# A change to a kernel

A Trainium2 kernel in Tile. Each change is traced through the code before it is run; then its result is given, and at the end why.

## The inputs

From the reference program:

~~~python
D_MODEL = 1024
BATCH = 1
SEQ = 512
DEPTH = 2
CHUNK = 64
Q_BLOCK = 128
N_MIXERS = 2
MEM_LEN = 256
MEM_WIDTH = D_MODEL // 4
MEM_HEADS = 4
MEM_HEAD_DIM = MEM_WIDTH // MEM_HEADS
TOKEN_WIDTH = D_MODEL - MEM_WIDTH
MIX_WIDTH = TOKEN_WIDTH + MEM_WIDTH
DIFF_HEAD_DIM = 64
DIFF_HEADS = TOKEN_WIDTH // (2 * DIFF_HEAD_DIM)
DIFF_PROJ = 3 * TOKEN_WIDTH + MEM_WIDTH
GLA_HEADS = 4
GLA_V_DIM = TOKEN_WIDTH // GLA_HEADS
GLA_K_DIM = GLA_V_DIM // 2
GLA_GATE_RANK = 16
GLA_GATE_TAU = 16.0
GLA_PROJ = 2 * GLA_HEADS * GLA_K_DIM + 2 * TOKEN_WIDTH + GLA_GATE_RANK + MEM_WIDTH
REL_BUCKETS = 32
REL_MAX_DIST = 128
D_FF = ((8 * D_MODEL // 3 + 127) // 128) * 128
CONV_WIDTH = 3
EPS = 1e-6
N_DIFF_LAYERS = (DEPTH + N_MIXERS - 1) // N_MIXERS
N_GLA_LAYERS = DEPTH // N_MIXERS
kernel_name = 'hybrid_diffattn_gla_memxattn_convffn'
_drawn_inputs = setup_inputs
def setup_inputs(seed: int = 0) -> dict:
    key = jax.random.key(seed)
    ks = jax.random.split(key, 21)
    f32 = jnp.float32
    def nrm(k, shape, scale):
        return jax.random.normal(k, shape, f32) * scale
    def gain(k, shape):
        return 1.0 + 0.05 * jax.random.normal(k, shape, f32)
    return {
        'x': nrm(ks[0], (BATCH, SEQ, D_MODEL), 1.0),
        'mem': nrm(ks[1], (BATCH, MEM_LEN, D_MODEL), 1.0),
        'rel_bias': nrm(ks[2], (REL_BUCKETS, DIFF_HEADS), 0.5),
        'attn_norm': gain(ks[3], (DEPTH, D_MODEL)),
        'ffn_norm': gain(ks[4], (DEPTH, D_MODEL)),
        'mem_norm': gain(ks[5], (DEPTH, D_MODEL)),
        'w_in_diff': nrm(ks[6], (N_DIFF_LAYERS, D_MODEL, DIFF_PROJ), D_MODEL ** -0.5),
        'diff_qk_norm': gain(ks[7], (N_DIFF_LAYERS, 2, DIFF_HEAD_DIM)),
        'diff_lambda': nrm(ks[8], (N_DIFF_LAYERS, 4, DIFF_HEAD_DIM), 0.1),
        'diff_out_norm': gain(ks[9], (N_DIFF_LAYERS, 2 * DIFF_HEAD_DIM)),
        'w_in_gla': nrm(ks[10], (N_GLA_LAYERS, D_MODEL, GLA_PROJ), D_MODEL ** -0.5),
        'gla_gate_w': nrm(ks[11], (N_GLA_LAYERS, GLA_GATE_RANK, GLA_HEADS * GLA_K_DIM), GLA_GATE_RANK ** -0.5),
        'gla_gate_b': nrm(ks[12], (N_GLA_LAYERS, GLA_HEADS * GLA_K_DIM), 0.1),
        'gla_out_norm': gain(ks[13], (N_GLA_LAYERS, GLA_V_DIM)),
        'w_mem_kv': nrm(ks[14], (DEPTH, D_MODEL, 2 * MEM_WIDTH), D_MODEL ** -0.5),
        'mem_qk_norm': gain(ks[15], (DEPTH, 2, MEM_HEAD_DIM)),
        'w_out': nrm(ks[16], (DEPTH, MIX_WIDTH, D_MODEL), MIX_WIDTH ** -0.5),
        'w_up': nrm(ks[17], (DEPTH, D_MODEL, 2 * D_FF), D_MODEL ** -0.5),
        'conv_w': nrm(ks[18], (DEPTH, CONV_WIDTH, 2 * D_FF), CONV_WIDTH ** -0.5),
        'conv_b': nrm(ks[19], (DEPTH, 2 * D_FF), 0.02),
        'w_down': nrm(ks[20], (DEPTH, D_FF, D_MODEL), D_FF ** -0.5),
    }
def setup_inputs(seed=0):
    import zlib
    import numpy as np
    out = dict(_drawn_inputs(seed))
    spreads = {}
    factors = {'mem_norm': 8.0,
     'gla_gate_b': 3.493,
     'gla_out_norm': 12.316,
     'mem_qk_norm': 8.0,
     'conv_b': 2.956}
    for name, (base, spread) in spreads.items():
        noise = np.random.default_rng([zlib.crc32(name.encode()), seed]).standard_normal(out[name].shape)
        drawn = base * np.exp(spread * noise) if base else spread * noise
        out[name] = __import__('jax').numpy.asarray(drawn.astype(out[name].dtype))
    for name, factor in factors.items():
        out[name] = (out[name] * factor).astype(out[name].dtype)
    return out
~~~

## The kernel

This version passes the check below. Parts that the changes do not touch are left out, as marked.

~~~python
import math
from bisect import bisect
from collections import deque
from contextlib import ExitStack
from itertools import cycle
import concourse.bass as bass
import concourse.tile as tile
from concourse import mybir
from concourse._compat import with_exitstack
F32 = mybir.dt.float32
F32R = mybir.dt.float32r
I32 = mybir.dt.int32
AF = mybir.ActivationFunctionType
ALU = mybir.AluOpType
AX = mybir.AxisListType
PSUM = bass.MemoryType.PSUM
DRAM = bass.MemoryType.DRAM
D = 1024
S = 512
KT = D // 128
NB = S // 128
MEM = 256
DFF = 2816
NJ = 2 * DFF // 128
EPS = 1e-6
LAM_INIT = 0.8 - 0.6 * math.exp(-0.3 * 0)
WTILE = 1024
HALVES = (4, 4, 3)
XS = 36
WB = 6
TOGETHER = (((0, 2), (0, 0)), ((0, 3),), ((0, 1), (1, 1)), ((1, 2), (1, 0)), ((1, 3),))
NT = 3 * len(TOGETHER)
VNAMES = ('v0', 'v0', 'v2')
SCRIPT = """
# ... lines 35 to 39 left out
    L4 P2 4.55 P3 1.62 V2 T3 2.27 T4
    L5 M6 s0 V3 b1 2.6 V4 1.3 T5 1.3
    L7 M8 3.5 T6 F0 3.64 b0
    V5 T7 8.42 V6 s1 N5 N4 F1
    L9 V7 P4 b2 4.45 T8 T9 s2 3.0
    L10 V8 3.55 X P5 q0
    L11 b3 V9 T10 4.2
# ... lines 47 to 50 left out
ORDER = (('v', 0), ('qk', 1), ('kv', 0), ('qk', 2), ('vm', 2), ('kv', 1))
GLA = ("""
# ... lines 53 to 71 left out
PASS = ([[(0, (0, 1, 2)), (1, (0, 1, 2)), (2, (0, 1, 2)), (3, (0, 1, 2))],
# ... lines 73 to 75 left out
def _pieces():
    plan = []
    def piece(key, name, i, ks, *ranges):
        plan.append((key, name, i, ks, ranges))
    for l in range(2):
# ... lines 81 to 89 left out
                elif key[0] == "vm":
                    p = key[1]
                    piece(key, w, 0, K8, (1536 + 256 * p, 1792 + 256 * p), (2304, 2560))
                else:
                    p = key[1]
                    piece(key, w, 0, K8, (1536 + 256 * p, 2048 + 256 * p))
        else:
            w = "w_in_gla"
            piece(("gm", 1), w, 0, K8, (2304, 2576))
            for c in range(5):
                piece(("g", c), w, 0, K8, (512 * c, min(512 * c + 512, 2304)))
        for i, part in enumerate(PASS[l]):
            for c, ks in part:
                piece(("o", l, i, c), "w_out", l, ks, (256 * c, 256 * c + 256))
        base = 0
        for nq in HALVES:
            for q in range(base, base + nq):
                ks = (6, 7, 4, 5, 0, 1, 2, 3) if q in SEVEN else K8
                piece(("ua", l, q), "w_up", l, ks, (256 * q, 256 * q + 256))
                piece(("ug", l, q), "w_up", l, K8, (DFF + 256 * q, DFF + 256 * q + 256))
            for c in range(4):
                whole = base + nq == sum(HALVES) and (l == 0 or c == 3)
                piece(("dw" if whole else "dn", l, base, c), "w_down", l, tuple(range(2 * base, 2 * base + 2 * nq)),
                      (256 * c, 256 * c + 256))
            base += nq
    return plan
def _blocks():
    out = []
    for key, name, i, ks, ranges in _pieces():
        w = sum(b - a for a, b in ranges)
        step = WTILE // w
        out.append([(name, i, ks[j:j + step], ranges, w) for j in range(0, len(ks), step)])
    return out
SEVEN = ()
SUMS_AT = {}
TURNS = ('mm', 'mm', 'sm', 'sm', 'lg', 'lg', 'tp', 'tp')
class Filler:
    def __init__(self):
        self.q = deque()
        self.credit = 0.0
    def add(self, cost, fn):
        self.q.append((cost, fn))
    def mark(self, name):
        self.q.append((0.0, name))
    def _pop(self):
        cost, fn = self.q.popleft()
        if isinstance(fn, str):
            return fn
        fn()
        self.credit -= cost
        return None
    def fill(self, us):
        self.credit = min(self.credit, 0.0) + us
        while self.q and (self.credit > 0 or isinstance(self.q[0][1], str)):
            self._pop()
    def need(self, name):
        if any(fn == name for _, fn in self.q):
            credit = self.credit
            while self._pop() != name:
                pass
            self.credit = credit
    def flush(self):
        while self.q:
            self._pop()
        self.credit = 0.0
@with_exitstack
def trunk(ctx, tc, head_d, x_t, mem_t, wpack, cols_a_d, cols_d, conv_d, gate_d, rel_bias, diff_lambda, consts, onehot, out):
    nc = tc.nc
    mm = nc.tensor.matmul
    V, A, G = nc.vector, nc.scalar, nc.gpsimd
    perm = ctx.enter_context(tc.tile_pool(name="perm", bufs=1))
    xs = ctx.enter_context(tc.tile_pool(name="xs", bufs=1))
    wp = ctx.enter_context(tc.tile_pool(name="wp", bufs=2))
    cp = ctx.enter_context(tc.tile_pool(name="cp", bufs=4))
    ps = ctx.enter_context(tc.tile_pool(name="ps", bufs=2, space=PSUM))
    dr = ctx.enter_context(tc.tile_pool(name="dr", bufs=1, space=DRAM))
    ctx.enter_context(tc.manual_schedule(engines={mybir.EngineType.PE}))
    def bank(tag):
        return ps.tile([128, 512], F32, name=f"ps_{tag}", tag=tag)
    def xtile():
        return xs.tile([128, S], F32, name="xt", tag="xs", bufs=XS)
    def split_tiles(pool=None, tag="xs", bufs=XS):
        pool = pool or xs
        return (pool.tile([128, S], F32R, name=tag + "h", tag=tag, bufs=bufs),
                pool.tile([128, S], F32R, name=tag + "l", tag=tag, bufs=bufs))
    def small(name, bufs=None):
        return cp.tile([128, 16], F32, name=name, tag=name, bufs=bufs)
    def blk(b, w=128):
        return slice(w * b, w * b + w)
    C = perm.tile([128, 536], F32, name="C")[:, :512]
    ident = C[:, 0:128]
    MP, MF = C[:, 128:256].bitcast(I32), C[:, 256:384].bitcast(I32)
    eps = perm.tile([128, 1], F32, name="eps")
    V.memset(eps, EPS)
    def transpose(dst, src):
        n = src.shape[0]
        nc.tensor.transpose(dst, src, ident[:n, :n])
    def tables(name):
        tc.keep_in_program_order(A.preload_act_table_set(name))
    def newton(v, y, t):
        V.tensor_mul(t, y, y)
        V.scalar_tensor_tensor(t, t, -0.5, v, op0=ALU.mult, op1=ALU.mult)
        V.scalar_tensor_tensor(y, t, 1.5, y, op0=ALU.add, op1=ALU.mult)
    def rsqrt(src, n, inv, on_dve=False, y=None, later=False):
        v, t = small("rs_v")[:, :n], small("rs_t")[:, :n]
        y = small("rs_y")[:, :n] if y is None else y
        V.tensor_scalar(v, src, inv, EPS, op0=ALU.mult, op1=ALU.add)
        if on_dve:
# ... lines 198 to 208 left out
    plan, blocks, made = _pieces(), _blocks(), []
    at = [0]
    def split_weights(c, raw, hi, lo, pin=False):
        ins = A.copy(hi[:, c], raw[:, c])
        if pin:
            tc.keep_in_program_order(ins)
        V.tensor_sub(lo[:, c], raw[:, c], hi[:, c].bitcast(F32))
    def raw_tile():
        return wp.tile([128, WTILE], F32, name="raw", tag="raw", bufs=3)
    def load_raw(raw, n):
        nc.sync.dma_start(raw[:, :n], wpack[at[0], :, :n])
        at[0] += 1
        return raw
    order = [(i, len(b[2]), b[4]) for i, piece in enumerate(blocks) for b in piece]
    first_of = [sum(len(q) for q in blocks[:i]) for i in range(len(blocks) + 1)]
    done, raw_q = [0], deque()
    def ahead():
        while len(raw_q) < 3 and done[0] + len(raw_q) < len(order):
            _, n, w = order[done[0] + len(raw_q)]
            raw_q.append(load_raw(raw_tile(), n * w))
    def combined(raw, n, plain):
        pairs = n // 2
        full = lambda t: t[:, :512 * pairs].rearrange("p (j i c) -> p j i c", j=pairs, i=4)
        (h0, l0), (h1, l1) = [tuple(wp.tile([128, WTILE], F32R, name=t, tag=t, bufs=WB) for t in ("whi", "wlo"))
                              for _ in range(2)]
        r, wsum, js = full(raw), sum_tile(), pairs - plain
        a12, a22, a11, a21 = (r[:, plain:, i] for i in range(4))
        sv = wsum[:, :512 * js].rearrange("p (i j c) -> p i j c", i=4, j=js)
# ... lines 237 to 258 left out
    def by_seven(i):
        key = plan[i][0]
        return key[0] == "dn" or key[0] == "ua" and key[2] in SEVEN
    def sum_tile():
        return sum_pool[0].tile([128, WTILE], F32, name="wsum", bufs=2)
    def make_block(raws=None):
        i, n, w = order[done[0]]
        if raws is None:
            ahead()
            raw = raw_q.popleft()
        else:
            raw = raws.pop(0)
        done[0] += 1
        while len(made) <= i:
            made.append([])
        if by_seven(i):
            made[i] += combined(raw, n, int(plan[i][0][0] == "ua" and not made[i]))
        else:
            hi, lo = (wp.tile([128, WTILE], F32R, name=t, tag=t, bufs=WB) for t in ("whi", "wlo"))
            split_weights(slice(0, n * w), raw, hi, lo, i == 2)
            made[i] += [(hi[:, blk(j, w)], lo[:, blk(j, w)]) for j in range(n)]
        if raws is None:
            ahead()
    used, sum_pool = [0], [None]
    def weights(key, by_block=False):
        i = used[0]
        assert plan[i][0] == key, (plan[i][0], key)
        limit = first_of[i] + WB if by_block else first_of[min(i + 2, len(plan))]
        while done[0] < min(max(limit, first_of[i + 1]), len(order)):
            make_block()
        used[0] += 1
        parts, made[i] = made[i], None
        return parts
    def freed(i, k):
        if k in [sum(len(b[2]) for b in blocks[i][:j + 1]) - 1 for j in range(len(blocks[i]))] and done[0] < len(order):
            make_block()
    def split(hi, lo, src, gain):
        A.activation(hi, src, AF.Copy, scale=gain)
        V.scalar_tensor_tensor(lo, src, gain, hi.bitcast(F32), op0=ALU.mult, op1=ALU.subtract)
    F = Filler()
    def gemm(sh, sl, nb, key, w, evac, hook=None, late=False, spare=False):
        got, open_ = [], {}
        piece = [q[0] for q in plan].index(key)
        def unit(b, k0, k1):
# ... lines 303 to 314 left out
            if k1 == KT:
                if hook is not None and b == 0:
                    hook()
                evac(b, open_.pop(b))
# ... lines 319 to 323 left out
    def product(p, parts, n, pairs, ids=None, total=None):
        ids = range(len(parts)) if ids is None else ids
        total = len(parts) if total is None else total
        first, last = (ids[0], ids[-1]) if len(ids) == total else (0, total - 1)
        for i in ids:
            (hi, lo), (bh, bl) = parts[i], pairs[i]
            mm(p, hi[:, blk(n)], bh, start=i == first, stop=False)
            mm(p, hi[:, blk(n)], bl, start=False, stop=False)
            mm(p, lo[:, blk(n)], bh, start=False, stop=i == last)
    xT = [None] * KT
    xh, xl = [None] * KT, [None] * KT
    xres = dr.tile([KT, 128, S], F32, name="xres")
    bias_d = dr.tile([6, 640], F32, name="bias_d")
    cols_a = perm.tile([128, 32], F32, name="cols_a")
    cols = perm.tile([128, 26], F32, name="cols")
    cv = [perm.tile([128, 4, NJ], F32, name=f"cv{l}") for l in range(2)]
    nlam = perm.tile([128, 1], F32, name="nlam")
    kmT = [None, perm.tile([128, 2, MEM], F32, name="kmT1")]
    vm = [None, perm.tile([128, 2, MEM], F32, name="vm1")]
    r_x = perm.tile([128, 3, 4], F32, name="r_x")
    r_mem = perm.tile([128, 2], F32, name="r_mem")
    def col(i, t=cols):
        return t[:, i:i + 1]
# ... lines 347 to 354 left out
    def group_norm(pool, y, nb, ng, d, on_dve=False, pin=False):
        ss = small("ss")
        for b in range(0, nb, 2):
            sq = xtile()[:, :2 * ng * d]
            A.activation(sq, y[:, b:b + 2].rearrange("p b n -> p (b n)"), AF.Square)
            ins = V.reduce_sum(ss[:, b * ng:(b + 2) * ng], sq.rearrange("p (g d) -> p g d", d=d), axis=AX.X)
            if pin and b == 0:
                tc.keep_in_program_order(ins)
        r = rsqrt(ss[:, :nb * ng], nb * ng, 1.0 / d, on_dve)
        yv = y.rearrange("p b (g d) -> p (b g) d", d=d)
        V.tensor_mul(yv, yv, r.unsqueeze(2).to_broadcast([128, nb * ng, d]))
    def bias_parts(rb, rs):
        V.tensor_copy(rs[:64, :6], rb)
        V.tensor_sub(rs[32:64, :6], rb[32:64], rs[32:64, :6].bitcast(F32))
    def bias_rows(rs, oh):
        out = []
        for tag, c in (("lg", slice(0, 512)), ("tp", slice(512, 640))):
            p = bank(tag)[:, :c.stop - c.start]
            mm(p, rs, oh[:, c], start=True, stop=True)
            out.append(p[:6])
        return out
    def lam(lv, lp):
        l2 = small("l2", 1)[:, :2]
        lv4 = lv.rearrange("p (a c b) -> p a c b", a=2, c=2)
        V.tensor_mul(lp, lv4[:, :, 0], lv4[:, :, 1])
        V.reduce_sum(l2, lp, axis=AX.X)
        A.activation(l2, l2, AF.Exp)
        V.scalar_tensor_tensor(nlam, l2[:, 1:2], -LAM_INIT, l2[:, 0:1], op0=ALU.add, op1=ALU.subtract)
# ... lines 383 to 385 left out
    def squares(src, acc):
        sq = xtile()
        A.activation(sq, src, AF.Square)
        if acc[0] is not None:
            V.tensor_add(sq, sq, acc[0])
        acc[0] = sq
    def token_rsqrt(tag, sq, nb, y, on_dve=False):
        p, ss = bank(tag), small("ss")[:, :nb]
        for b in range(nb):
            transpose(p[:, blk(b)], sq[:, blk(b)])
        V.reduce_sum(ss, p[:, :128 * nb].rearrange("p (b n) -> p b n", b=nb), axis=AX.X)
        return rsqrt(ss, nb, 1.0 / D, on_dve, y=y)
    def small_vectors():
        for c in (c_dq, c_mq(0), c_mq(1)):
            V.tensor_scalar_mul(c, c, 0.125)
        V.tensor_scalar_mul(c_do, c_do, 1.0 - LAM_INIT)
        for t in range(3):
            V.tensor_scalar_mul(c_go(t), c_go(t), 0.5)
        lam(lv, xtile()[:, 0:128].rearrange("p (a b) -> p a b", a=2))
    E = mybir.EngineType
    load = nc.sync.dma_start
    with tc.tile_pool(name="ini", bufs=1) as ip, tc.manual_schedule(engines={E.Activation, E.DVE, E.Pool, E.SP}):
        rb = ip.tile([64, 6], F32, name="rb")
        rs = ip.tile([128, 128], F32R, name="rs")
        oh_raw = ip.tile([64, 640], F32, name="oh_raw")
        oh = ip.tile([128, 640], F32R, name="oh")
# ... lines 412 to 418 left out
        raws = [ip.tile([128, WTILE], F32, name=f"raw{i}") for i in range(4)]
        for t in (blk(0, S // 2), blk(1, S // 2)):
            A.dma_start(raws[0][:, t], wpack[0, :, t])
        head = ip.tile([128, 32 + S], F32, name="head")
# ... lines 423 to 429 left out
        load(cols_a, cols_a_d)
        at[0] = 4
        load(ident, consts[:, 0:128])
        for i in range(2):
# ... lines 434 to 442 left out
        def operands(k):
            if k % 2 == 0:
                split_w[0] = [wp.tile([128, WTILE], F32R, name=n, tag=n, bufs=WB) for n in ("whi", "wlo")]
            c = blk(k % 2, S)
            hi, lo = split_w[0]
            xh[k], xl[k] = split_tiles()
            if k == 0:
                for t in (blk(0, S // 2), blk(1, S // 2)):
                    V.tensor_copy(hi[:, t], raws[0][:, t])
                V.tensor_sub(lo[:, c], raws[0][:, c], hi[:, c].bitcast(F32))
                for t in (blk(0, S // 2), blk(1, S // 2)):
                    split(xh[0][:, t], xl[0][:, t], xT[0][:, t], col(0, head))
            else:
                split(xh[k], xl[k], xT[k], col(k, head))
                split_weights(c, raws[k // 2], hi, lo)
            parts.append((hi[:, c], lo[:, c]))
            squares(xT[k], acc)
        operands(0)
        for k in range(KT):
# ... lines 462 to 479 left out
            terms = (xh[k], hi), (xh[k], lo), (xl[k], hi)
            full, left, right = slice(0, S), blk(0, S // 2), blk(1, S // 2)
            todo = [(b, i, full) for b in range(NB) for i in range(3)]
            if k == 0:
                todo = [(0, 0, left), (1, 0, left), (0, 0, right), (1, 0, right)] + sorted(
                    [u for u in todo if u[:2] not in ((0, 0), (1, 0))], key=lambda u: u[1])
            for b, i, t in todo:
                xp, w = terms[i]
                mm(first[b][:, t], xp[:, blk(b)], w[:, t], start=k == 0 and i == 0 and t is not right,
                   stop=k == KT - 1 and i == 2)
    for c in range(2):
# ... lines 491 to 497 left out
    def mem_squares():
        for i in range(4):
            squares(memT[i], mem_acc)
        sq = mem_acc[0]
        V.tensor_add(sq[:, 0:256], sq[:, 0:256], sq[:, 256:512])
# ... lines 503 to 505 left out
        def operands(ks=range(KT)):
            if l == 0 and km[0] is None:
                mem_squares()
            if km[0] is None:
                km[0] = xtile().rearrange("p (b n) -> p b n", b=2)
            for k in ks:
                if k % 2 == 0:
                    mh, ml = split_tiles()
                c = blk(k % 2, 256)
                hs[k], ls[k] = mh[:, c], ml[:, c]
                split(hs[k], ls[k], memT[k // 2][:, c], c_mem(l, k))
        def ev(b, p):
            A.activation(km[0][:, b], p[:, :256], AF.Copy, scale=r_mem[:, b:b + 1])
            A.activation(vm[l][:, b], p[:, 256:], AF.Copy, scale=r_mem[:, b:b + 1])
        def keys(tag="lg"):
            F.need(f"kv{l}")
            p = bank(tag)
            for hp in range(2):
                for b in range(2):
                    transpose(p[:, 256 * hp + 128 * b:256 * hp + 128 * b + 128], km[0][:, b, blk(hp)])
            A.activation(kmT[l].rearrange("p a b -> p (a b)"), p, AF.Copy, scale=c_mk(l))
# ... lines 527 to 531 left out
        def __init__(self, pool, l, qm, mix, on_dve):
            self.pool, self.l, self.qm, self.mix, self.on_dve = pool, l, qm, mix, on_dve
            self.live = {}
        def norm(self):
            group_norm(self.pool, self.qm, NB, 4, 64, self.on_dve, self.l == 1)
        def queries(self):
            self.qT = [xtile() for _ in range(2)]
            for hp in range(2):
                p = bank("tp")
                for b in range(NB):
                    transpose(p[:, blk(b)], self.qm[:, b, blk(hp)])
                A.activation(self.qT[hp], p, AF.Copy, scale=c_mq(self.l))
        def logits(self, *blocks):
            banks = [(bank(tag), bank(tag)) for _, tag in zip(blocks, ("lg", "sm") if self.l else ("lg", "tp"))]
            for b, pl in zip(blocks, banks):
                for hp in range(2):
                    for j in range(2):
                        hh = blk(j, 64)
                        mm(pl[j][:, blk(hp, 256)], self.qT[hp][hh, blk(b)], kmT[self.l][hh, hp], start=True, stop=True)
            for b, pl in zip(blocks, banks):
                self.softmax(b, pl)
# ... lines 553 to 566 left out
        def turn(self, u, tag="tp"):
            pe = self.live[u]
            pt = bank(tag)
            for t in range(4):
                transpose(pt[:, blk(t)], pe[:, blk(t)])
            pT = xtile()
            (V.tensor_copy if self.l or u % 2 == 0 else A.copy)(pT, pt)
            self.live[u] = pT
# ... lines 575 to 590 left out
    def do(script, doing):
        for what in script.split():
            if what[0].isdigit():
                F.fill(float(what))
            else:
                doing[what[0]](int(what[1:] or 0))
    def diff_layer(pool, mix, acc):
        r = r_x[:, 0]
        qm = pool.tile([128, NB, MEM], F32, name="qm", bufs=1)
        kmT[0] = pool.tile([128, 2, MEM], F32, name="kmT0", bufs=1)
        vm[0] = pool.tile([128, 2, MEM], F32, name="vm0", bufs=1)
        vm1 = pool.tile([128, NB, 256], F32, name="v0", bufs=1)
        vv = pool.tile([128, NB, 512], F32, name="vv", bufs=1)
        vs = [vv[:, :, 0:256], vv[:, :, 256:512], vm1]
        qk = {}
        def halves(d0, d1):
            def ev(b, p):
                A.activation(d0[:, b], p[:, :256], AF.Copy, scale=r[:, b:b + 1])
                A.activation(d1[:, b], p[:, 256:], AF.Copy, scale=r[:, b:b + 1])
            return ev
        def project_qk(pr):
            qk[pr] = (pool.tile([128, NB, 256], F32, name="qs", bufs=1),
                      pool.tile([128, NB, 256], F32, name="ks", bufs=1))
            gemm(xh, xl, NB, ("qk", pr), 512, halves(*qk[pr]))
            F.mark(f"qk{pr}")
        heads, pairs, scales = {}, {}, {}
        def norms(pr, i):
            F.need(f"qk{pr}")
            group_norm(pool, qk[pr][i], NB, 4, 64)
        def prepare(h):
            pr, j = divmod(h, 2)
            t2 = []
            for src, g, nm in zip(qk[pr], (c_dq, c_dk), ("qT", "kT")):
                dst = pool.tile([128, S], F32, name=nm, bufs=3)
# ... lines 625 to 632 left out
        live = {}
        def members(t):
            pr, s = divmod(t, len(TOGETHER))
            out, at = [], 0
            for j, i in TOGETHER[s]:
                out.append((2 * pr + j, i, 4 * j + i, at))
                at += 128 * (i + 1)
            return pr, out, at
        def bias(h):
            bt = heads[h]["bt"] = pool.tile([128, S], F32, name="bt", bufs=2)
            src = bass.AP(tensor=bias_d.tensor, offset=bias_d[h].offset + 1, ap=[[1, 128], [1, 512]])
            nc.sync.dma_start(bt, src)
            G.memset(bt[0:64, 0:64], -1e30)
        def logits(t, tag="lg"):
            pr, group, _ = members(t)
            P = pairs[pr]
# ... lines 649 to 681 left out
        def turn(t):
            _, _, n = members(t)
            pt = bank("tp")
            for c in range(0, n, 128):
                transpose(pt[:, c:c + 128], live[t][:, c:c + 128])
            wT = xtile()
            A.copy(wT[:, :n], pt[:, :n])
            live[t] = wT
        def values(t):
            pr, group, _ = members(t)
            wT = live.pop(t)
            for h, i, _, at in group:
                H = heads[h]
# ... lines 695 to 700 left out
                H["left"] -= 1
                if H["left"] == 0:
                    output(h, pairs[pr]["s2"][:, 0, 4 * H["j"]:4 * H["j"] + NB])
        def output(h, s0):
# ... lines 705 to 711 left out
            def scale():
                close()
                V.tensor_mul(rs, rs, y)
                o = heads[h]["o"] = pool.tile([128, NB, 128], F32, name="o", bufs=2)
                V.tensor_mul(o, po.rearrange("p (b d) -> p b d", d=128),
                                     rs.unsqueeze(2).to_broadcast([128, NB, 128]))
            scales[h] = scale
        def finish(h):
            p = bank("tp")
            for b in range(NB):
                transpose(p[:, blk(b)], heads[h]["o"][:, b])
            mh, ml = split_tiles()
            split(mh, ml, p, c_do)
            mix[h] = (mh, ml)
        qk[0] = (pool.tile([128, NB, 256], F32, name="qs", bufs=1),
                 pool.tile([128, NB, 256], F32, name="ks", bufs=1))
# ... lines 728 to 734 left out
        for key in ORDER:
# ... lines 736 to 739 left out
            elif key[0] == "vm":
                gemm(xh, xl, NB, key, 512, halves(vs[key[1]], qm))
                F.mark(f"v{key[1]}")
            else:
# ... lines 744 to 759 left out
    def gla_layer(pool, mix, acc):
        r = r_x[:, 2]
        qm = pool.tile([128, NB, MEM], F32, name="qm", bufs=1)
        q = pool.tile([128, NB, 384], F32, name="q", bufs=1)
        k = pool.tile([128, NB, 384], F32, name="k", bufs=1)
        v = pool.tile([128, NB, 768], F32, name="gv", bufs=1)
        rr = pool.tile([128, NB, 768], F32, name="rr", bufs=1)
        gl = xtile().rearrange("p (b n) -> p b n", b=NB)
        G.memset(gl, 0.0)
        gl3, gw3 = split_tiles()
        gl3, gw3 = gl3[:96], gw3[:96, :384]
        rq, rh = small("rq", 2), small("rh", 1)
        def scales():
            token_rsqrt("sm", acc[0], NB, r_x[:, 2], True)
            V.tensor_scalar_mul(rq[:, :NB], r, 96.0 ** -0.5)
            V.tensor_scalar_mul(rh[:, :NB], r, 0.5)
        def copy(dst, src, b, sc=r):
            A.activation(dst, src, AF.Copy, scale=sc[:, b:b + 1])
        def ev_gl(b, p):
            copy(gl[:, b, :16], p[:, :16], b)
            copy(qm[:, b], p[:, 16:], b)
        def ev_r(b, p, off, w):
            th = xtile()[:, :w]
            d = rr[:, b, off:off + w]
            A.activation(th, p, AF.Tanh, scale=rh[:, b:b + 1])
            copy(d, p, b)
            V.scalar_tensor_tensor(d, th, 1.0, d, op0=ALU.add, op1=ALU.mult)
        def ev0(b, p):
            copy(q[:, b], p[:, :384], b, rq)
            copy(k[:, b, :128], p[:, 384:], b)
        def ev1(b, p):
            copy(k[:, b, 128:], p[:, :256], b)
            copy(v[:, b, :256], p[:, 256:], b)
# ... lines 793 to 809 left out
        def turn_gate(i):
            p = bank("tp")
            for b in range(NB):
                transpose(p[:, blk(b)], gl[:, b])
            A.copy(gl3[0:16], p[:16])
            A.copy(gl3[64:80], p[:16])
            V.tensor_sub(gl3[32:48], p[:16], gl3[0:16].bitcast(F32))
# ... lines 817 to 820 left out
        def decay_sums(h):
            pz = bank(("lg", "sm")[h % 2])
            mm(pz[:96], gw3[:, blk(h, 96)], gl3, start=True, stop=True)
            t, la = xtile()[:96], xtile()[:96]
            A.activation(t, pz[:96], AF.Abs)
            A.activation(t, t, AF.Exp, scale=-1.0)
            A.activation(t, t, AF.Ln, bias=1.0)
            V.scalar_tensor_tensor(la, pz[:96], 0.0, t, op0=ALU.min, op1=ALU.subtract)
            sums[h] = pool.tile([96, S], F32, name=f"gs{h}", bufs=1)
            V.tensor_tensor_scan(sums[h], keep, la, 0.0, op0=ALU.mult, op1=ALU.add)
# ... lines 831 to 854 left out
        def products(h):
# ... lines 856 to 862 left out
            x = qx[h] = pool.tile([96, NB, 192], F32, name="qx", bufs=2)
# ... lines 864 to 870 left out
        def scores(h):
            pp = bank("lg")
            for b in range(NB):
                mm(pp[:, blk(b)], ke[:, blk(b)], qi[:, blk(b)], start=True, stop=True)
            V.copy_predicated(sv, MF.unsqueeze(1).to_broadcast([128, NB, 128]),
                              pp.rearrange("p (b n) -> p b n", b=NB))
        def past_scores(h, b2):
            pp = bank("lg")
            for b in (2 * b2, 2 * b2 + 1):
                mm(pp[:, blk(b % 2, 192)], ki[:, blk(b)], qx[h][:, b], start=True, stop=True)
            pv = pp[:, :384].rearrange("p (b c n) -> p b c n", b=2, c=3)
            V.copy_predicated(
                sv[:, 2 * b2:2 * b2 + 2].rearrange("p b (c n) -> p b c n", c=2),
                MP.rearrange("p (c n) -> p c n", c=2).unsqueeze(1).to_broadcast([128, 2, 2, 64]), pv[:, :, 0:3:2])
            A.copy(sv[0:64, 2 * b2:2 * b2 + 2, 64:128], pv[0:64, :, 1])
        def turn_keys(h):
            pt = bank("tp")
            for b in range(3):
                transpose(pt[:, blk(b, 96)], ed[:, blk(b)])
            kd[h] = pool.tile([128, 3, 96], F32, name="kd", bufs=1)
            A.copy(kd[h].rearrange("p b d -> p (b d)"), pt[:, :288])
        state = {}
        def states(h, b2):
            if h:
                F.need("v")
            p = bank("lg")
            bs = (0, 1) if b2 == 0 else (2,)
            for b in bs:
                mm(p[:96, blk(b % 2, 192)], kd[h][:, b], v[:, b, blk(h, 192)], start=True, stop=True)
            for b in bs:
                sl = p[:96, blk(b % 2, 192)]
                sn = pool.tile([96, 192], F32, name="st", bufs=4)
# ... lines 903 to 907 left out
        def outputs(h, b2):
            hv = blk(h, 192)
            if b2 == 0:
                o_[h] = pool.tile([128, NB, 192], F32, name="go", bufs=2)
            po = bank("sm")
            for b in (2 * b2, 2 * b2 + 1):
                oc = blk(b % 2, 192)
                mm(po[:, oc], s[:, blk(b)], v[:, b, hv], start=True, stop=b == 0)
                if b:
                    mm(po[:, oc], qx[h][:, b, 0:128], state[b - 1], start=False, stop=True)
            A.copy(o_[h][:, 2 * b2:2 * b2 + 2].rearrange("p b d -> p (b d)"), po[:, :384])
        rn = {}
        def norm(h):
            ss = small("ss")[:, :NB]
            for b in range(0, NB, 2):
                sq = xtile()[:, :384]
                A.activation(sq, o_[h][:, b:b + 2].rearrange("p b n -> p (b n)"), AF.Square)
                V.reduce_sum(ss[:, b:b + 2], sq.rearrange("p (g d) -> p g d", d=192), axis=AX.X)
            rn[h] = rsqrt(ss, NB, 1.0 / 192, True, y=small("rs0")[:, :NB])
        def gate(h):
            F.need(f"r{h // 2}")
            for b in range(NB):
                hv = rr[:, b, blk(h, 192)]
                V.scalar_tensor_tensor(hv, o_[h][:, b], rn[h][:, b:b + 1], hv, op0=ALU.mult, op1=ALU.mult)
        def finish(t):
            p = bank("tp")
            for b in range(NB):
                transpose(p[:, blk(b)], rr[:, b, blk(t)])
            mh, ml = split_tiles()
            split(mh, ml, p, c_go(t % 3))
            mix[t] = (mh, ml)
# ... lines 939 to 945 left out
    def load_x(src):
        for k in range(KT):
            xT[k] = xtile()
            nc.sync.dma_start(xT[k], src[k])
    def update(n, p, gain, acc):
        V.tensor_add(xT[n], xT[n], p)
        if gain is None:
            return
        xh[n], xl[n] = split_tiles()
        split(xh[n], xl[n], xT[n], gain(n))
        squares(xT[n], acc)
    def out_proj(l, mix, part, acc, late=None):
        got, kk = {}, dict(PASS[l][part])
        turns = cycle(("mm", "mm", "sm", "sm") if late is not None else ("mm", "sm") if acc else ("mm",))
        def unit(n, i):
            c, ks = n // 2, kk[n // 2]
            if i == 0:
                if c not in got:
                    got[c] = weights(("o", l, part, c))
                got["p", n] = bank(next(turns))
            p = got["p", n]
            product(p, got[c], n % 2, [mix[k] for k in ks], (i,))
            if i == len(ks) - 1:
                update(n, p, None if acc is None else (lambda k: c_ffn(l, k)), acc)
        def give(units):
            for u in units:
                F.add(0.65, lambda u=u: unit(*u))
        units = [(2 * c + n, i) for c, ks in PASS[l][part] for n in range(2) for i in range(len(ks))]
        if late is None:
            return give(units)
        early = [u for u in units if u[0] < 4 and kk[u[0] // 2][u[1]] != late]
        if l == 0:
            early.sort(key=lambda u: u[1] >= 2)
        give([u for u in early if u[0] < 3])
        return lambda: give([u for u in early if u[0] == 3] + [u for u in units if u not in early])
    gate_raw = [None]
    def ffn(pool, l, acc):
        rB = pool.tile([128, S], F32, name="rB", bufs=1)
# ... lines 984 to 986 left out
        live = done[0] - first_of[used[0]]
        left, right = blk(0, 256), blk(1, 256)
        def take(n):
            nb[0] += n
            return [bank(TURNS[i % 8]) for i in range(nb[0] - n, nb[0])]
        def refill():
            nonlocal live
            while done[0] < min(len(order), first_of[min(used[0] + 2, len(plan))]) and live + sizes[done[0]] <= WB:
                live += sizes[done[0]]
                make_block()
        def begin(key):
            nonlocal live
            assert plan[used[0]][0] == key, (plan[used[0]][0], key)
            used[0] += 1
            refill()
            return used[0] - 1
        def whole_piece(i):
            nonlocal live
            while done[0] < first_of[i + 1]:
                live += sizes[done[0]]
                make_block()
            assert live <= WB
            return made[i]
        def release(i, n, all_of_it=False):
            nonlocal live
            live -= n
            if all_of_it:
                made[i] = None
            refill()
        def ctile():
            return pool.tile([128, S], F32, name="cvo", bufs=6)
        def up(i, n):
            p, = take(1)
            product(p, whole_piece(i), n, tokens)
            if n == 1:
                release(i, 2, True)
            return p
        def up_by_seven(i):
            b, seen = take(4), set()
            where = [(2, left), (0, left), (0, right), (1, left), (3, right), (2, right), (3, left)]
            for m, ks in enumerate(((6, 7), (4, 5), (0, 1), (2, 3))):
                while len(made) <= i or len(made[i]) <= m:
                    refill()
                part = made[i][m]
# ... lines 1031 to 1033 left out
                else:
                    for r in steps:
                        c, h = where[r]
                        (hi, lo), (vh, vl) = part[r], sums_of[ks][r]
                        for t, (w, v) in enumerate(((hi, vh), (hi, vl), (lo, vh))):
                            mm(b[c][:, h], w, v, start=c > 1 and c not in seen, stop=m == 3 and t == 2 and r in (2, 5, 6, 3))
                            seen.add(c)
                if m % 2:
                    release(i, 2, m == 3)
            u, w = ctile(), ctile()
            A.copy(u[:, left], b[2][:, left])
            V.tensor_add(w[:, right], u[:, left], b[2][:, right])
            V.tensor_add(u[:, right], w[:, right], b[3][:, right])
            V.tensor_add(w[:, left], w[:, right], b[3][:, left])
            V.tensor_add(w[:, right], u[:, right], b[3][:, left])
            V.tensor_add(b[0], b[0], u)
            V.tensor_add(b[1], b[1], w)
            return b[:2]
        def conv(p, j):
            V.tensor_mul(p, p, rB)
            c = ctile()
            A.activation(c, p, AF.Identity, scale=cv[l][:, 2, j:j + 1], bias=cv[l][:, 3, j:j + 1])
            V.scalar_tensor_tensor(c[:, 1:], p[:, :S - 1], cv[l][:, 1, j:j + 1], c[:, 1:], op0=ALU.mult, op1=ALU.add)
            V.scalar_tensor_tensor(c[:, 2:], p[:, :S - 2], cv[l][:, 0, j:j + 1], c[:, 2:], op0=ALU.mult, op1=ALU.add)
            return c
        def row_scales(sq):
            p = bank("tp")
            (one, _), (hi, lo) = split_tiles(), split_tiles()
            G.memset(one[:, :128].bitcast(F32), 1.0)
            A.copy(hi, sq)
            V.tensor_sub(lo, sq, hi.bitcast(F32))
            mm(p, one[:, :128], hi, start=True, stop=False)
            mm(p, one[:, :128], lo, start=False, stop=True)
            v, t = xtile(), xtile()
            A.activation(rB, p, AF.Ln, scale=1.0 / D, bias=eps)
            V.tensor_scalar(v, p, 1.0 / D, EPS, op0=ALU.mult, op1=ALU.add)
            A.activation(rB, rB, AF.Exp, scale=-0.5)
            newton(v, rB, t)
        def mid_tile():
            return xs.tile([128, S], F32R, name="mid", tag="xs", bufs=XS)
        def parts_of(t, hi, lo):
            A.copy(hi, t)
            V.tensor_sub(lo, t, hi.bitcast(F32))
        def combine(b2, b1, bh, bl, fh, fl, E, parts):
            t = sum_tile()
            q = [blk(i, 256) for i in range(4)]
            E.tensor_sub(t[:, q[0]], b1[:, right], b1[:, left])
            E.tensor_sub(t[:, q[1]], b2[:, right], t[:, q[0]])
            E.tensor_sub(t[:, q[2]], b2[:, right], b1[:, right])
            E.tensor_sub(t[:, q[3]], b2[:, left], t[:, q[1]])
            parts(t)
            return q
        def operands(h, lo, bh, bl, fh, fl):
            two = lambda hi, lw, c: (hi[:, c], lw[:, c])
            return [(fh, fl), two(bh, bl, left), two(bh, bl, right), (h[3], lo[3]), (h[0], lo[0]), (h[1], lo[1]),
                    (h[2], lo[2])]
        def mid_sums(c2, ops, E):
            h, lo = (pool.tile([128, 2 * S], F32R, name="mid2", bufs=8) for _ in range(2))
            def parts(t):
                for c in ((blk(0, S), blk(1, S)) if E is V else (blk(0, 2 * S),)):
                    parts_of(t[:, c], h[:, c], lo[:, c])
            q = combine(*c2, *ops, E, parts)
            return operands([h[:, c] for c in q], [lo[:, c] for c in q], *ops)
        def scaled(k):
            t = ctile()
            A.activation(t, xT[k], AF.Copy, scale=c_ffn(l, k))
            return t
        def token_sums(ks):
            (bh, bl), (fh, fl) = (tokens[k] for k in ks)
            tiles = [split_tiles() for _ in range(2)]
            def parts(t):
                for i, (hi, lo) in enumerate(tiles):
                    parts_of(t[:, blk(i, S)], hi, lo)
            combine(scaled(ks[0]), scaled(ks[1]), None, None, None, None, G, parts)
            h, lo = ([t[i][:, c] for t in tiles for c in (left, right)] for i in range(2))
            sums_of[ks] = operands(h, lo, bh, bl, fh[:, left], fl[:, left])
        place = [(2, left), (0, left), (0, right), (1, left), (1, right), (2, right), (3, left)]
        steps, close = (1, 2, 0, 5, 4, 6, 3), {2: 0, 5: 2, 6: 3, 3: 1}
        def down(base, nq, mids, pairs, last, acc2):
            first = used[0]
            whole = [plan[first + c][0][0] == "dw" for c in range(4)]
            banks, seen = {}, [set() for _ in range(4)]
            def start(c):
                begin(("dw" if whole[c] else "dn", l, base, c))
                banks[c] = take(2 if whole[c] else 4)
            def emitted(c, m):
                if m == nq - 1 or m % 2:
                    release(first + c, 1 if whole[c] else 2, m == nq - 1)
            def seven(c, m, some=steps):
                while len(made) <= first + c or len(made[first + c]) <= m:
                    refill()
                for i in some:
                    b, h = place[i]
                    (hi, lo), (bh, bl) = made[first + c][m][i], mids[m][i]
                    for t, (w, v) in enumerate(((hi, bh), (hi, bl), (lo, bh))):
                        mm(banks[c][b][:, h], w, v, start=b not in seen[c], stop=m == nq - 1 and t == 2 and i in close)
                        seen[c].add(b)
                if some[-1] != steps[-1]:
                    return
                emitted(c, m)
                if m == nq - 1:
                    decode(c)
            def decode(c):
                b, x1, x2, u, y = banks[c], xT[2 * c], xT[2 * c + 1], ctile(), ctile()[:, left]
                A.copy(u[:, left], b[2][:, left])
                V.tensor_add(x1, x1, b[0])
                V.tensor_add(y, u[:, left], b[2][:, right])
                V.tensor_add(u[:, right], y, b[1][:, right])
                V.tensor_add(y, y, b[3][:, left])
                V.tensor_add(x2, x2, b[1])
                V.tensor_add(x1, x1, u)
# ... lines 1145 to 1149 left out
            def eight(c, n, m0, m1, total=nq):
                parts = whole_piece(first + c)
                product(banks[c][n], parts, n, pairs, range(2 * m0, 2 * m1), 2 * total)
# ... lines 1153 to 1175 left out
            if whole[3]:
# ... lines 1177 to 1181 left out
                V.tensor_add(xT[7], xT[7], banks[3][1])
                for t, p, queue in zip((left, right), take(2), (nc.sync, nc.scalar)):
                    p = p[:, :S // 2]
                    parts = made[first + 3]
# ... lines 1186 to 1188 left out
        base, acc2 = 0, None
        for part, nq in enumerate(HALVES):
            mids, pairs = [], []
            last = part == len(HALVES) - 1
            for q in range(base, base + nq):
                a, c2, ops, ca = begin(("ua", l, q)), [], [], None
                if q in SEVEN:
                    ca = [conv(p, 2 * q + n) for n, p in enumerate(up_by_seven(a))]
                g = None
                for n in range(2):
                    ua = None if ca else up(a, n)
                    if g is None:
                        g = begin(("ug", l, q))
                    ug = up(g, n)
# ... lines 1203 to 1210 left out
                    if n == 0 or last:
                        ops += [mid_tile(), mid_tile()]
                        parts_of(cn, *ops[-2:])
                        pairs.append(ops[-2:])
                    else:
                        m = mid_tile()
                        ops += [m[:, left], m[:, right]]
                        parts_of(cn[:, left], *ops[-2:])
                    if 2 * q + n in SUMS_AT:
                        token_sums(SUMS_AT[2 * q + n])
                if last:
                    ops[2:] = [t[:, left] for t in ops[2:]]
                if not last or l == 1:
                    mids.append(mid_sums(c2, ops, V if end else G))
            acc2 = [None]
            if last and l == 0:
                tables("natural_log_exp_and_others")
                gw = gate_raw[0] = ctile()[:96, :384]
                G.memset(gw, 0.0)
                for b in range(3):
# ... lines 1231 to 1235 left out
    for l in range(2):
        with tc.tile_pool(name=f"at{l}", bufs=2) as pool:
# ... lines 1238 to 1241 left out
            else:
                gla_layer(pool, mix, sums)
                out_proj(1, mix, len(PASS[1]) - 1, acc)
                F.flush()
        with tc.tile_pool(name=f"ff{l}", bufs=2) as pool:
# ... lines 1247 to 1250 left out
    same = (i[:, None] // 64) == (i[None, :] // 64)
# ... lines 1252 to 1262 left out
def kernel(**inputs):
# ... lines 1264 to 1271 left out
    def wide(a, n):
        return a.reshape(n, 128).T
    blocks = [b for piece in _blocks() for b in piece]
    wpack = np.zeros((len(blocks), 128, WTILE), np.float32)
    for i, (name, l, ks, ranges, w) in enumerate(blocks):
        t = f[name][l].reshape(-1, 128, f[name].shape[-1])[list(ks)]
        t = np.concatenate([t[:, :, a:b] for a, b in ranges], axis=-1)
        wpack[i, :, :len(ks) * w] = t.transpose(1, 0, 2).reshape(128, -1)
    go = f["gla_out_norm"][0]
    two = lambda a: np.concatenate([a, a], axis=-1).reshape(-1, 128).T
# ... lines 1282 to 1299 left out
    for name, a in layouts.items():
        a = np.ascontiguousarray(a)
        arrays[f"in_{name}_dram"] = a
        args.append(nc.dram_tensor(f"in_{name}_dram", a.shape, mybir.dt.from_np(a.dtype),
                                   kind="ExternalInput").ap())
    args.append(nc.dram_tensor("out_0_dram", (KT, 128, S), F32, kind="ExternalOutput").ap())
# ... lines 1306 to 1310 left out
~~~

## The check

Each version is built for the chip and then run in the instruction-level simulator with its race detector on. The run must end, and the outputs must be finite and agree with the reference within bounds. A version can fail by a data race, a semaphore race, a deadlock, NaN or inf, wrong values, a read of memory that it has not written, or a refusal by the build. The simulator fills memory that was never written with NaN and refuses most reads of bytes that still belong to an earlier tile. Tile gives a tile its slot at its first write; tiles of one tag take their slots in the order in which the code first writes them, while other ready work may be reordered; a deadlock over slots is found when the kernel is built. The race detector takes semaphore waits and drains, with what follows from them, as order. Queue order serves between TensorE's matmuls and transposes, except in the row-tile case below; on another engine it does not order a compute instruction's write after an earlier compute instruction's read, whatever the distance. It also counts as data races, when nothing orders them, two engines on one PSUM bank and 32-partition quadrant, reads included; two matmuls from different row tiles of one tiling mode into one bank and quadrant; and two Pool instructions in which different Q7 cores both read or both write the same 16 partitions, the cores being counted from each operand's start partition. A wait on an engine's compute instruction covers its earlier compute instructions. Most reads of SBUF or PSUM bytes last written under another tensor's name are refused, padding included.

## Change 1, to the kernel above

~~~diff
--- before.py
+++ after.py
@@ -120,8 +120,8 @@
         step = WTILE // w
         out.append([(name, i, ks[j:j + step], ranges, w) for j in range(0, len(ks), step)])
     return out
-SEVEN = ()
-SUMS_AT = {}
+SEVEN = (4,5,6,7,8,9)
+SUMS_AT = {5:(4,5),6:(0,1),7:(2,3)}
 TURNS = ('mm', 'mm', 'sm', 'sm', 'lg', 'lg', 'tp', 'tp')
 class Filler:
     def __init__(self):
@@ -1075,12 +1075,13 @@
             A.copy(hi, t)
             V.tensor_sub(lo, t, hi.bitcast(F32))
         def combine(b2, b1, bh, bl, fh, fl, E, parts):
-            t = sum_tile()
+            t = [ctile(), ctile()] if E is V else [sum_tile()]
             q = [blk(i, 256) for i in range(4)]
-            E.tensor_sub(t[:, q[0]], b1[:, right], b1[:, left])
-            E.tensor_sub(t[:, q[1]], b2[:, right], t[:, q[0]])
-            E.tensor_sub(t[:, q[2]], b2[:, right], b1[:, right])
-            E.tensor_sub(t[:, q[3]], b2[:, left], t[:, q[1]])
+            at = lambda i: t[i // 2][:, q[i % 2]] if E is V else t[0][:, q[i]]
+            E.tensor_sub(at(0), b1[:, right], b1[:, left])
+            E.tensor_sub(at(1), b2[:, right], at(0))
+            E.tensor_sub(at(2), b2[:, right], b1[:, right])
+            E.tensor_sub(at(3), b2[:, left], at(1))
             parts(t)
             return q
         def operands(h, lo, bh, bl, fh, fl):
@@ -1090,8 +1091,9 @@
         def mid_sums(c2, ops, E):
             h, lo = (pool.tile([128, 2 * S], F32R, name="mid2", bufs=8) for _ in range(2))
             def parts(t):
-                for c in ((blk(0, S), blk(1, S)) if E is V else (blk(0, 2 * S),)):
-                    parts_of(t[:, c], h[:, c], lo[:, c])
+                for i, x in enumerate(t):
+                    c = blk(i, 2 * S // len(t))
+                    parts_of(x, h[:, c], lo[:, c])
             q = combine(*c2, *ops, E, parts)
             return operands([h[:, c] for c in q], [lo[:, c] for c in q], *ops)
         def scaled(k):
@@ -1100,10 +1102,10 @@
             return t
         def token_sums(ks):
             (bh, bl), (fh, fl) = (tokens[k] for k in ks)
-            tiles = [split_tiles() for _ in range(2)]
+            tiles = [split_tiles(pool, "vs", 6) for _ in range(2)]
             def parts(t):
                 for i, (hi, lo) in enumerate(tiles):
-                    parts_of(t[:, blk(i, S)], hi, lo)
+                    parts_of(t[0][:, blk(i, S)], hi, lo)
             combine(scaled(ks[0]), scaled(ks[1]), None, None, None, None, G, parts)
             h, lo = ([t[i][:, c] for t in tiles for c in (left, right)] for i in range(2))
             sums_of[ks] = operands(h, lo, bh, bl, fh[:, left], fl[:, left])
~~~

### Trace

1. The diff, hunk by hunk.
 - `SEVEN = (4,5,6,7,8,9)` alters the row order `ks` of the six `ua` pieces in each layer, and makes `by_seven` true for them. `SUMS_AT = {5:(4,5),6:(0,1),7:(2,3)}` starts calls to `token_sums`.
 - `combine`: `t` becomes a list, two `ctile()` (tag `cvo`, 6 slots, [128, 512]) for the Vector engine, or one `sum_tile()` ([128, 1024]) for Pool. `at(i)` addresses quarter i.
 - `mid_sums.parts` walks the list.
 - `token_sums`: operand tiles move from tag `xs` (36 slots) to `split_tiles(pool, "vs", 6)`, and `t` is read as `t[0]`.

2. Does the weight order still agree between host and chip? Both sides use `_blocks()`: the host takes `t = f[name][l]...[list(ks)]`, and the chip counts `at[0]` through the same list. For q=4, `ks` is (6,7,4,5,0,1,2,3). With w=256, `step` is 4, so the blocks are (6,7,4,5) and (0,1,2,3). `up_by_seven` loops over (6,7), (4,5), (0,1), (2,3), the same order. This agrees.

3. Are all sums made before they are wanted? Key 5 is q=2, n=1; key 6 is q=3, n=0; key 7 is q=3, n=1. All three come before `up_by_seven` at q=4. The pair (6,7) has no entry in `SUMS_AT`. The call `combined(raw, n, int(... == "ua" and not made[i]))` passes plain=1 for the first block, which leaves its first pair uncombined, and the branch before `else:` in `up_by_seven` is left out, so how m=0 is multiplied is not seen. For m=1, 2, 3 the printed `sums_of[ks][r]` is the reading line.

4. The `combine` indices. For the Vector engine, `at(0)` and `at(1)` are the halves of `t[0]`, and `at(2)` and `at(3)` those of `t[1]`. For Pool, `at(i)` is `t[0][:, q[i]]`, columns 256i to 256i+256. In `parts`, two tiles give `2 * S // 2` = 512 columns, so `c` is 0..512 and then 512..1024. One tile gives 1024 columns, all of `h`. The returned `q` still indexes `h` and `lo`, whose layout is unchanged. Every quarter is written before `parts_of` reads it. The Pool operands are SBUF tiles, so the ban on Pool reaching PSUM is not touched.

5. `cvo` slots. At a Vector `mid_sums`, the two `c2` tiles and the two new ones make 4 of 6. In `token_sums`, `scaled` takes two, beside at most two held in `c2`, again 4. In `up_by_seven`, `u` and `w` die at the additions into `b[0]` and `b[1]`, before the two `conv` results. Six slots hold this.

6. SBUF space, since a new tag is added to the feed-forward pool. In bytes per partition:
 - `xs` 36×2048 = 73728; `raw` 3×4096 = 12288; `whi` and `wlo` 12×4096 = 49152.
 - Feed-forward pool: `rB` 2048, `cvo` 12288, `mid2` 8×4096 = 32768, `vs` 6×2048 = 12288, and `wsum` 8192 if it lives there (the line that sets `sum_pool` is left out).
 - `perm` with padding: 2144+32+128+128+1408+32+2048+2048+64+32 = 8064.
 - `cp`, in the printed lines: five names of 256, plus 64, 128 and 64 = 1536.

 The total of the printed tiles is 212352. The Trainium skill, on its SBUF page, gives 224 KiB less 16 KiB of descriptor scratch, about 208 KiB, which is 212992. Against that rough figure the printed tiles fit with 640 bytes left. A tile in an unseen line could change that, but nothing printed exceeds the limit.

7. How many `vs` tiles are there? `tiles = [split_tiles(pool, "vs", 6) for _ in range(2)]` makes two pairs, so four tiles per call. In `split_tiles` the names are `tag+"h"` and `tag+"l"`, but both pass `tag=tag, bufs=bufs`, so high and low parts share one set of six slots. It is not six each.

8. Trips by hand, layer 0.
 - Key 5: `token_sums((4,5))` first writes hi0, lo0, hi1, lo1, filling slots 0 to 3.
 - Key 6: `token_sums((0,1))` first writes hi0 and lo0 into slots 4 and 5. All six slots are then taken. Its hi1, the seventh tile, is first written by `A.copy(hi, t)` in `parts_of`, and needs one of the first six tiles to be released.
 - Key 7 would ask for four more, twelve in all.

9. Can one of the first six be released by then? `sums_of[ks]` holds `operands(h, lo, ...)`, where `h` and `lo` are the left and right halves of both pairs. The places 3 to 6 return h[3], h[0], h[1], h[2], so all four tiles of a call are matmul operands. The readers are the matmuls of `up_by_seven`, once for each q in 4 to 9. A tile is released after all its readers, so the (4,5) tiles are held until m=1 of q=9, and the first two (0,1) tiles until m=2 of q=9.

10. Can those readers run first? TensorE is under `manual_schedule(engines={mybir.EngineType.PE})`, so its order is that of the code. At q=4, m=2 multiplies with `sums_of[(0,1)]`, and place 5 or 6 needs h[2] or h[3], which lie in the second pair. That pair is unwritten because it has no slot. The last (4,5) reader, at q=9, lies behind it on the same queue. The write waits for a release, the release for matmuls at q=9, and those stand behind a matmul at q=4 that waits for the write. The cycle is closed.

11. Might the hidden branch break it? If the unseen lines multiplied (4,5) without its sums, those four tiles would be free after their writes, but (0,1) and (2,3) would still need eight tiles live together across q=4 to 9, against six slots. `range(2)` and `bufs=6` therefore leave no way out while the printed `else` reads any two of the pairs.

12. Other places, briefly. In `up_by_seven` each vector addition on PSUM takes one PSUM input, the other being `u` or `w`. `take(4)` asks for four of the eight banks, and `A.copy`, the vector additions and `conv` drain them. Neither gives an earlier failure.

13. Weighing. The slot cycle of steps 8 to 10 holds on every schedule and already arises in layer 0, and a slot deadlock is found at build. The tight space of step 6 is the only rival and fits on the printed figures. The forecast is a deadlock over the `vs` slots, reported when the kernel is built.

Verdict before the run: it deadlocks (chance of passing: 3 in 100).

### Result

The version deadlocked.

~~~text
DeadlockException: Deadlock detected!
Tile vsh_3282 (needed by I-3295, InstTensorCopy from kernel.py::1075) is waiting for a slot of tag 'vs' of pool 'ff0' (bufs=6); all of that tag's slots are held by vsh_3173, vsh_3175, vsh_3280, vsl_3174, vsl_3176, vsl_3281.
Tile raw_3480 (needed by I-3481, InstDMACopy from kernel.py::219) is waiting for a slot of tag 'raw' (without tag= or offset=, a tile's tag is its name) of pool 'wp' (bufs=3); all of that tag's slots are held by raw_3212, raw_3335, raw_3375.
Tile wsum_3471 (needed by I-3472, InstTensorTensor from kernel.py::238) is waiting for a slot of tag 'wsum' (without tag= or offset=, a tile's tag is its name) of pool 'ff0' (bufs=2); all of that tag's slots are held by wsum_3288, wsum_3400.
If the tiles on a line above must be live at the same time, raise bufs= for their tag or give some of them another tag.
  line 1308, in kernel: with _tile.TileContext(nc) as tc:
~~~

## Trying a fix

Steps 8 to 10 found this fault. The first line of the message is theirs: `vsh_3282` is the seventh tile, and the six holders are four of (4,5) and two of (0,1). A repair must end each set's life within one q, because step 6 leaves no room for twelve slots. `xT` cannot be the source then, since `decode` adds into it; `tokens` can.

~~~diff
--- before.py
+++ after.py
@@ -1029,4 +1029,6 @@
                     refill()
                 part = made[i][m]
+                if ks in SUMS_AT.values():
+                    token_sums(ks)
                 if m == 0:
                     for n in range(2):
@@ -1099,5 +1101,6 @@
         def scaled(k):
             t = ctile()
-            A.activation(t, xT[k], AF.Copy, scale=c_ffn(l, k))
+            hi, lo = tokens[k]
+            V.tensor_add(t, hi.bitcast(F32), lo.bitcast(F32))
             return t
         def token_sums(ks):
@@ -1219,6 +1222,4 @@
                         ops += [m[:, left], m[:, right]]
                         parts_of(cn[:, left], *ops[-2:])
-                    if 2 * q + n in SUMS_AT:
-                        token_sums(SUMS_AT[2 * q + n])
                 if last:
                     ops[2:] = [t[:, left] for t in ops[2:]]
~~~

Each set of four `vs` tiles is now read last by the matmuls that follow its call, so the next set waits for matmuls earlier in the code, and six slots serve. No space is added. Each value comes from `tokens` as high plus low, unaffected by `decode`. The risks are the left-out branch before `else:`, more use of `cvo` and `wsum`, and the seven-product path, which the deadlock had hidden from the check. A pass is likelier than not. Chance of passing: 77 in 100.

The patched version passed the check.

The pass confirms that six `vs` slots serve when each set is rebuilt at its use; the patched version was not run on a chip. The patch cures the fault. It gives up sums made once per layer, ahead of q=4: three calls become 18. The keys of `SUMS_AT` are now unused.

"leaves no room for twelve slots" is not shown: that total, 224640 bytes for the printed tiles, is over step 6's limit, under 224 KiB. So the "must" in "A repair must end each set's life within one q" is not shown either. The lines that set `tokens` are left out; that they hold the scaled values as high and low parts is read from their use, and the pass agrees with it.

## Why change 1 failed

A slot returns only after its tile's last reader, and TensorE keeps code order, so results kept for every q in `SEVEN` need slots for all sets at once. The rule comes from the code and the message, which does not name the matmuls. The `wsum` and `raw` waits are likely followers. Before the change, `SEVEN = ()` and `SUMS_AT = {}` meant that `token_sums` was never called.

On a chip. The build stops while the instructions are being ordered, so no program exists and nothing reaches a chip.

The trace in hindsight. Steps 7 to 10 decided it. Step 10 is false in "place 5 or 6 needs h[2] or h[3]": by `operands`, places 3 and 6 need h[3] and h[2], and place 5 is h[1]. The cycle stands, as `steps` includes 3 and 6.

Step 6's sum recounts to 212352, and the message settles that `wsum` is in pool ff0. Its "fit with 640 bytes left" is not shown as a margin by the patched version, which adds no space. Step 11's "leave no way out" holds only while the sums stay live from q=4 to 9: the patched version keeps `range(2)` and the six slots and passes. Steps 3 and 11 met the left-out branch of `up_by_seven`; the finding did not depend on it.

To carry over. When tiles are moved to a new tag, count the tiles per call times the calls whose results stay live until a late reader on an engine kept in code order, and compare that with `bufs`, remembering that differently named tiles may share one tag.
